# A change to a kernel

A Trainium2 kernel in Tile for eight cores. Each change is traced through the code before it is run; then its result is given, and at the end why.

## The inputs

From the reference program:

~~~python
D_MODEL = 1024
BATCH = 1
SEQ = 512
DEPTH = 1
DEC_BATCH = 1
DEC_SEQ = 2048
PAST_LEN = 128
HEAD_DIM = 64
DIFF_HEADS = D_MODEL // (4 * HEAD_DIM)
DIFF_VDIM = 2 * HEAD_DIM
DIFF_WIDTH = DIFF_HEADS * DIFF_VDIM
SWA_HEADS = D_MODEL // (2 * HEAD_DIM)
SWA_KV_HEADS = SWA_HEADS // 4
SWA_GROUP = SWA_HEADS // SWA_KV_HEADS
SWA_WIDTH = SWA_HEADS * HEAD_DIM
MIX_WIDTH = DIFF_WIDTH + SWA_WIDTH
WINDOW = 128
BLOCK = 128
QBLOCK = 128
N_EXPERTS = 16
EXPERT_FF = 1024
CAPACITY_FACTOR = 2
ROPE_THETA = 10000.0
EPS = 1e-6
W_DQ = DIFF_HEADS * 2 * HEAD_DIM
W_DK = DIFF_HEADS * 2 * HEAD_DIM
W_DV = DIFF_WIDTH
W_SQ = SWA_HEADS * HEAD_DIM
W_SK = SWA_KV_HEADS * HEAD_DIM
W_SV = SWA_KV_HEADS * HEAD_DIM
IN_WIDTH = W_DQ + W_DK + W_DV + W_SQ + W_SK + W_SV
kernel_name = "hymba_diff_band_gqa_expert_choice_encoder"
_drawn_inputs = setup_float32
def setup_float32(seed: int = 0) -> dict:
    key = jax.random.key(0)
    ks = jax.random.split(key, 24)
    f32 = jnp.float32
    nrm = lambda k, shape, s: jax.random.normal(k, shape, f32) * s
    gain = lambda k, shape: 1.0 + 0.05 * jax.random.normal(k, shape, f32)
    return {
        "x_prompt": nrm(ks[0], (BATCH, SEQ, D_MODEL), 1.0),
        "x_sample": nrm(ks[1], (DEC_BATCH, DEC_SEQ, D_MODEL), 1.0),
        "attn_norm": gain(ks[2], (DEPTH, D_MODEL)),
        "w_in": nrm(ks[3], (DEPTH, D_MODEL, IN_WIDTH), D_MODEL ** -0.5),
        "diff_q_norm": gain(ks[4], (DEPTH, HEAD_DIM)),
        "diff_k_norm": gain(ks[5], (DEPTH, HEAD_DIM)),
        "lambda_q1": nrm(ks[6], (DEPTH, HEAD_DIM), 0.1),
        "lambda_k1": nrm(ks[7], (DEPTH, HEAD_DIM), 0.1),
        "lambda_q2": nrm(ks[8], (DEPTH, HEAD_DIM), 0.1),
        "lambda_k2": nrm(ks[9], (DEPTH, HEAD_DIM), 0.1),
        "diff_subln": gain(ks[10], (DEPTH, DIFF_VDIM)),
        "swa_q_norm": gain(ks[11], (DEPTH, HEAD_DIM)),
        "swa_k_norm": gain(ks[12], (DEPTH, HEAD_DIM)),
        "swa_sink": nrm(ks[13], (DEPTH, SWA_HEADS), 0.5),
        "w_out": nrm(ks[14], (DEPTH, MIX_WIDTH, D_MODEL), MIX_WIDTH ** -0.5),
        "ffn_norm": gain(ks[15], (DEPTH, D_MODEL)),
        "w_router": nrm(ks[16], (DEPTH, D_MODEL, N_EXPERTS), D_MODEL ** -0.5),
        "w_gate": nrm(ks[17], (DEPTH, N_EXPERTS, D_MODEL, EXPERT_FF), D_MODEL ** -0.5),
        "w_up": nrm(ks[18], (DEPTH, N_EXPERTS, D_MODEL, EXPERT_FF), D_MODEL ** -0.5),
        "w_down": nrm(ks[19], (DEPTH, N_EXPERTS, EXPERT_FF, D_MODEL), EXPERT_FF ** -0.5),
    }
def setup_float32(seed=0):
    import zlib
    import numpy as np
    out = dict(_drawn_inputs(seed))
    spreads = {}
    factors = {'lambda_q1': 87.24,
     'lambda_k2': 100.924,
     'swa_q_norm': 6.672,
     'swa_k_norm': 8.0,
     'swa_sink': 8.0,
     'lambda_k1': 3.313}
    for name, (base, spread) in spreads.items():
        noise = np.random.default_rng([zlib.crc32(name.encode()), seed]).standard_normal(out[name].shape)
        drawn = base * np.exp(spread * noise) if base else spread * noise
        out[name] = __import__('jax').numpy.asarray(drawn.astype(out[name].dtype))
    for name, factor in factors.items():
        out[name] = (out[name] * factor).astype(out[name].dtype)
    return out
def setup_inputs():
    return {k: jnp.asarray(v).astype(jnp.bfloat16) for k, v in setup_float32(0).items()}
~~~

## The kernel

This version passes the check below. Parts that the changes do not touch are left out, as marked.

~~~python
import math
from contextlib import ExitStack
from itertools import chain
import numpy as np
import ml_dtypes
import concourse.bass as bass
from concourse import mybir
BF = mybir.dt.bfloat16
F32 = mybir.dt.float32
I32 = mybir.dt.int32
F32R = mybir.dt.float32r
ALU = mybir.AluOpType
ACT = mybir.ActivationFunctionType
AX = mybir.AxisListType
AXES = ("core_a", "core_b", "hbm")
NEG = -1.0e30
EPS = 1e-6
SAFE = 40.0 / 8.0
FAR = 20480.0
LAM_INIT = 0.8 - 0.6 * math.exp(0.0)
def input_shard_spec():
    return {
        "x_prompt": (None, AXES, None),
        "x_sample": (None, AXES, None),
        "w_gate": (None, AXES, None, None),
        "w_up": (None, AXES, None, None),
        "w_down": (None, AXES, None, None),
    }
def _tables():
# ... lines 30 to 34 left out
    for m in range(128):
        if m % 64 < 32:
            rot[m + 32, m] = -1.0
        else:
            rot[m - 32, m] = 1.0
    iota = np.broadcast_to(np.arange(128, dtype=f32), (128, 128))
# ... lines 41 to 51 left out
    cc = np.zeros((128, 2, 2, 7), f32)
# ... lines 53 to 64 left out
    t["cg"] = np.concatenate([rst2, drow.reshape(128, 48), qt, lt], 1).astype(f32)
    t["tloc"] = tl.astype(f32).copy()
    inv = 1.0 / (10000.0 ** (np.arange(0, 64, 2, dtype=f32) / 64))
    fr = inv[(p % 64) % 32].astype(f32)
# ... lines 69 to 88 left out
def kernel(tc, ins, outs):
    nc = tc.nc
    V, S, G, T, SY = nc.vector, nc.scalar, nc.gpsimd, nc.tensor, nc.sync
    GROUPS = [list(range(8))]
# ... lines 93 to 96 left out
    def open_pool(stack, name, bufs=1, side="left"):
        return stack.enter_context(tc.sbuf_pool(name=name, bufs=bufs, side=side, reuse_waits="tile"))
    def psA(dt=F32):
        return psum.tile([128, 1024 if dt == F32 else 2048], dt, name="psA", tag="A", bufs=2)
    def psB(dt=F32):
        return psum.tile([128, 512 if dt == F32 else 1024], dt, name="psB", tag="B", bufs=2)
    def psC(dt=F32):
        return psum.tile([128, 512 if dt == F32 else 1024], dt, name="psC", tag="C", bufs=2)
# ... lines 105 to 113 left out
    TT = [128, 128, 64]
    xin = p1.tile([128, 3, 1024], BF, name="xin")
    wo = p1.tile([128, 8, 1024], BF, name="wo")
    mixs = p1.tile([128, 4, 320], BF, name="mixs")
    mixd = p1.tile([128, 8, 160], BF, name="mixd")
    mixp = p1.tile([128, 4, 64], BF, name="mixp")
    def wtile(nm):
        return wpool.tile([128, 8, 1024], BF, name=nm, tag="w", bufs=3)
    big = [wtile("w_in0"), wtile("w_in1"), pj.tile([128, 8, 256], BF, name="w_in2")]
    def wi(k, a, n):
        return big[a // 1024][:, k, a % 1024:a % 1024 + n]
    xs, xp = ins["x_sample"], ins["x_prompt"]
    wiv = ins["w_in"][0].rearrange("(k p) c -> p k c", p=128)
    def const_h(nm):
        a = tabs[nm]
        return nc.inline_tensor(a, name="tb_" + nm), (BF if a.dtype == ml_dtypes.bfloat16 else F32), list(a.shape)
    def cload(nm, eng, pool=const):
        h, dt, shp = const_h(nm)
        tl = pool.tile(shp, dt, name="c_" + nm)
        eng.dma_start(out=tl[:], in_=h[:])
        return tl
    def cload_core(nm, pool=const):
        h, dt, shp = const_h(nm)
        tl = pool.tile(shp[1:], dt, name="c_" + nm)
        SY.dma_start(out=tl[:], in_=h[bass.ds(pid, 1)].rearrange("o p f -> (o p) f"))
        return tl
    grow = const.tile([16, 128], BF, name="grow")
    V.memset(grow[:], 0.0)
    gsub = const.tile([1, 128], BF, name="gsub")
    gnrm = const.tile([4, 64], BF, name="gnrm")
    SY.dma_start(out=xin[:, 0, :], in_=xs[0, 0:128])
    cb0 = cload("cb0", SY)
    ident, blk, rot = cb0[:, 0:128], cb0[:, 128:256], cb0[:, 256:384]
    SY.dma_start(out=xin[:, 1, :], in_=xs[0, 128:256])
    SY.dma_start(out=grow[0:8, :], in_=ins["attn_norm"][0].rearrange("(k p) -> k p", p=128))
    SY.dma_start(out=xin[0:64, 2, :], in_=xp[0])
    SY.dma_start(out=big[1][:, :, 0:512], in_=wiv[:, :, 1024:1536])
    for i, n in enumerate(["swa_k_norm", "swa_q_norm", "diff_k_norm", "diff_q_norm"]):
        SY.dma_start(out=gnrm[i:i + 1, :], in_=ins[n][0:1, :])
    SY.dma_start(out=gsub[:], in_=ins["diff_subln"][0:1, :])
    pid = SY.partition_id()
    cs = cload_core("cs", pj)
    for a, b in ((512, 1024), (0, 512)):
        SY.dma_start(out=big[a // 1024][:, :, a % 1024:a % 1024 + 512], in_=wiv[:, :, a:b])
    SY.dma_start(out=big[2][:], in_=wiv[:, :, 2048:2304])
    SY.dma_start(out=big[1][:, :, 512:1024], in_=wiv[:, :, 1536:2048])
# ... lines 160 to 162 left out
    lv = const.tile([128, 4, 64], BF, name="lv")
    for i, n in enumerate(["lambda_q1", "lambda_k1", "lambda_q2", "lambda_k2"]):
        G.dma_start(out=lv[:, i, :], in_=ins[n][0:1, :].to_broadcast([128, 64]))
    gqk = const.tile([1, 2, 64], BF, name="gqk")
    G.dma_start(out=gqk[:, 0, :], in_=ins["diff_q_norm"][0:1, :])
    G.dma_start(out=gqk[:, 1, :], in_=ins["diff_k_norm"][0:1, :])
    snk = const.tile([128, 12], BF, name="snk")
    G.dma_start(out=snk[:, 0:8], in_=ins["swa_sink"][0:1, :].to_broadcast([128, 8]))
    for x in range(2):
        V.tensor_copy(out=snk[64 * x:64 * x + 64, 8:12], in_=snk[64 * x:64 * x + 64, x:8:2])
    cf = cload("cf", G)
    jj, rst, ccnt = cf[:, 0:7], cf[:, 7:55], cf[:, 55:83]
    wr = const.tile([128, 8, 16], BF, name="wr")
    G.dma_start(out=wr[:], in_=ins["w_router"][0].rearrange("(k p) e -> p k e", p=128))
    fg = const.tile([128, 1024], BF, name="fg")
    G.dma_start(out=fg[:], in_=ins["ffn_norm"][0:1, :].to_broadcast([128, 1024]))
    base = const.tile([128, 1], F32, name="base")
    wov = ins["w_out"][0]
    W = {}
    def load_w(nm, e, tl, after=None):
        if after is not None:
            V.tensor_copy(out=tl[0:1, 0, 0:1], in_=after)
        SY.dma_start(out=tl[:], in_=ins["w_" + nm][0, e].rearrange("(k p) f -> p k f", p=128))
        W[nm, e] = tl
    epsc = const.tile([128, 1], F32, name="epsc")
    V.memset(epsc[:], EPS)
    eps2 = const.tile([128, 1], F32, name="eps2")
    V.memset(eps2[:], EPS * EPS)
    pg_ = psB(BF)
    T.transpose(out=pg_[:, 0:16], in_=grow[:], identity=ident[0:16, 0:16])
    gcol = const.tile([128, 16], F32, name="gcol")
    V.tensor_copy(out=gcol[:, 0:8], in_=pg_[:, 0:8])
    anorm = gcol[:, 0:8]
    def rsqrt(out, in_, scale, tmp):
        S.activation(out=tmp, in_=in_, func=ACT.Ln, scale=scale, bias=epsc[0:in_.shape[0]])
        S.activation(out=out, in_=tmp, func=ACT.Exp, scale=-0.5)
    ssx = pj.tile([128, 3], F32, name="ssx")
    V.memset(ssx[:], 1.0)
    rx = pj.tile([128, 3], F32, name="rx")
    tmpx = pj.tile([128, 3], F32, name="tmpx")
    xT = pj.tile([128, 8, 320], BF, name="xT")
    xL = pj.tile([128, 8, 320], BF, name="xL")
    for t in range(3):
        M = TT[t]
        ps = psB(BF).rearrange("p (k f) -> p k f", k=8)
        for k in range(8):
            T.transpose(out=ps[:, k, 0:M], in_=xin[0:M, t, 128 * k:128 * k + 128], identity=ident[0:M, 0:M])
        tm = wk.tile([128, 8, 128], F32, name="tm", bufs=2)
        V.tensor_tensor(out=tm[:, :, 0:M], in0=ps[:, :, 0:M], in1=anorm.unsqueeze(2).to_broadcast([128, 8, M]), op=ALU.mult)
        S.copy(out=xT[:, :, 128 * t:128 * t + M], in_=tm[:, :, 0:M])
        G.tensor_tensor(out=xL[:, :, 128 * t:128 * t + M], in0=tm[:, :, 0:M], in1=xT[:, :, 128 * t:128 * t + M], op=ALU.subtract)
    for t in range(3):
        M = TT[t]
        sqj = psA()
        S.activation(out=sqj[0:M, :], in_=xin[0:M, t, :], func=ACT.Square, accum_out=ssx[0:M, t:t + 1])
    rsqrt(rx[:], ssx[:], 1.0 / 1024, tmpx[:])
    ee = pj.tile([128, 3], F32, name="ee")
    S.activation(out=ee[:], in_=ssx[:], func=ACT.Identity, scale=EPS / 1024, bias=eps2[:])
    pe_ = psB()
    for t in range(3):
        M = TT[t]
        dg = wk.tile([128, 128], BF, name="dge")
        V.tensor_scalar(out=dg[:], in0=ident, scalar1=ee[:, t:t + 1], scalar2=None, op0=ALU.mult)
        T.matmul(pe_[:, 128 * t:128 * t + M], lhsT=ones, rhs=dg[:, 0:M], start=(t == 0), stop=True, skip_group_check=True)
    erow = pj.tile([128, 320], BF, name="erow")
    S.activation(out=erow[:], in_=pe_[:, 0:320], func=ACT.Copy, scale=1.0 / 128)
    def xcols(ap, t):
        return ap[:, 128 * t:128 * t + TT[t]]
    qs = att.tile([128, 8, 160], BF, name="qs")
    ks = att.tile([128, 8, 320], BF, name="ks")
    vs = att.tile([128, 8, 3, 130], BF, name="vs")
    qr = att.tile([128, 8, 160], BF, name="qr")
    kr = att.tile([128, 8, 320], BF, name="kr")
    vr = att.tile([128, 8, 3, 130], BF, name="vr")
    qp = att.tile([128, 2, 8, 160], BF, name="qp")
    kr1 = att.tile([128, 8, 320], BF, name="kr1")
    sks = att.tile([128, 320], F32, name="sks")
    svs = att.tile([128, 3, 128], BF, name="svs")
    sqp = att.tile([128, 8, 320], F32R, name="sqp")
    skd = nc.dram_tensor("skd", [12, 128, 320], F32)
    svd = nc.dram_tensor("svd", [12, 128, 384], BF)
    zt = pj.tile([128, 384], BF, name="zt")
    zf = pj.tile([128, 320], F32, name="zf")
# ... lines 246 to 255 left out
        G.dma_start(out=skd[r], in_=zf[:])
        G.dma_start(out=svd[r], in_=zt[:])
    def project(n, col, write):
# ... lines 259 to 266 left out
        sq = wk.tile([128, 320], BF, name="sq")
        S.activation(out=sq[:], in_=z[:, 0:320], func=ACT.Square)
        zc = wk.tile([128, 320], dt, name="zc" + n[0])
        zs = wk.tile([128, 320], dt, name="zs" + n[0])
        V.tensor_tensor(out=zc[:], in0=z[:, 0:320], in1=cs[:, 0:320], op=ALU.mult)
        V.tensor_tensor(out=zs[:], in0=z[:, 0:320], in1=cs[:, 320:640], op=ALU.mult)
        ps = psA()
# ... lines 274 to 277 left out
        lnt = wk.tile([128, 320], F32, name="lnt", bufs=1)
        rs = wk.tile([128, 320], F32, name="rs")
        S.activation(out=lnt[:], in_=ps[:, 0:320], func=ACT.Ln)
        S.activation(out=rs[:], in_=lnt[:], func=ACT.Exp, scale=-0.5)
        write(ps[:, 512:832], rs)
    for t in range(3):
        M = TT[t]
        ps = psB()
# ... lines 286 to 288 left out
        S.activation(out=vs[0:M, 0::2, t, 0:128], in_=pv, func=ACT.Copy, scale=rx[0:M, t:t + 1])
        V.tensor_scalar(out=vs[0:M, 1::2, t, 0:128], in0=pv, scalar1=rx[0:M, t:t + 1], scalar2=None, op0=ALU.mult)
    pg2 = psB(BF)
    T.transpose(out=pg2[0:64, 0:4], in_=gnrm[:], identity=ident[0:4, 0:4])
    T.transpose(out=pg2[:, 8:9], in_=gsub[:], identity=ident[0:1, 0:1])
    for x in range(2):
        V.tensor_copy(out=gcol[64 * x:64 * x + 64, 8:12], in_=pg2[0:64, 0:4])
    V.tensor_copy(out=gcol[:, 12:13], in_=pg2[:, 8:9])
    V.tensor_copy(out=base[:], in_=cs[:, 640:641])
    dgm, rgm = {}, {}
    for i, n in enumerate(["sk", "sq", "dk", "dq"]):
        dt = F32R if n[0] == "s" else BF
        d = const.tile([128, 128], dt, name="dg_" + n)
        r = const.tile([128, 128], dt, name="rg_" + n)
        V.tensor_scalar(out=d[:], in0=ident, scalar1=gcol[:, 8 + i:9 + i], scalar2=None, op0=ALU.mult)
        V.tensor_scalar(out=r[:], in0=rot, scalar1=gcol[:, 8 + i:9 + i], scalar2=None, op0=ALU.mult)
        dgm[n], rgm[n] = d, r
    sublng = const.tile([128, 1], F32, name="sublng")
    V.tensor_scalar(out=sublng[:], in0=gcol[:, 12:13], scalar1=1.0 - LAM_INIT, scalar2=None, op0=ALU.mult)
    for h in range(4):
        def wr_k(a, rs, h=h):
            V.tensor_tensor(out=ks[:, 2 * h, :], in0=a, in1=rs[:], op=ALU.mult)
            G.tensor_copy(out=ks[:, 2 * h + 1, :], in_=ks[:, 2 * h, :])
        project("dk", 512 + 128 * h, wr_k)
    for h in range(4):
        def wr_q(a, rs, h=h):
            for lo, hi, o in ((0, 256, 0), (256, 320, 128)):
                V.tensor_tensor(out=qs[:, 2 * h:2 * h + 2, o:o + (hi - lo) // 2],
                                in0=a[:, lo:hi].rearrange("p (x f) -> p x f", x=2),
                                in1=rs[:, lo:hi].rearrange("p (x f) -> p x f", x=2), op=ALU.mult)
        project("dq", 128 * h, wr_q)
    with tc.collective(replica_groups=GROUPS, shared_outs=[kr[:], vr[:], qr[:]], sems=3) as cc:
# ... lines 321 to 324 left out
        cc.remote_dma_broadcast_einops(qr[:], qs[:], remote_sem=s4, rearrange="R p S f -> S p R f")
        cc.wait_inc(s1, 16, acquire=[vr[:]])
        cc.wait_inc(s0, 16, acquire=[kr[:]])
        cc.wait_inc(s4, 16, acquire=[qr[:]])
    for c in range(2):
        V.tensor_copy(out=qp[64 * c:64 * c + 64, c], in_=qr[64 * c:64 * c + 64])
    for i in range(4):
        V.tensor_copy(out=kr1[64:128, 2 * i:2 * i + 2, :], in_=kr[64:128, 2 * i:2 * i + 2, :])
        V.memset(kr[64:65, 2 * i:2 * i + 2, :], 1.0)
    kc = (kr, kr1)
    for t in range(3):
        M = TT[t]
        ps = psB()
        for k in range(8):
            T.matmul(ps[0:M, 0:128], lhsT=xcols(xT[:, k, :], t), rhs=wi(k, 2176, 128), start=(k == 0), stop=(k == 7))
        S.activation(out=svs[0:M, t, :], in_=ps[0:M, 0:128], func=ACT.Copy, scale=rx[0:M, t:t + 1])
    def wr_sk(a, rs):
        V.tensor_tensor(out=sks[:].bitcast(F32R), in0=a, in1=rs[:], op=ALU.mult)
    project("sk", 2048, wr_sk)
    for j in range(4):
        def wr_sq(a, rs, j=j):
            g = j // 2
            for x in range(2):
                pr = slice(64 * x, 64 * x + 64)
                V.tensor_tensor(out=sqp[64 * g:64 * g + 64, 2 * j + x, :], in0=a[pr, :], in1=rs[pr, :], op=ALU.mult)
        project("sq", 1536 + 128 * j, wr_sq)
    with tc.collective(replica_groups=GROUPS, shared_outs=[skd[2:10], svd[2:10]], sems=2) as cc:
        s2, s3 = cc.sems
        cc.remote_dma_broadcast_einops(skd[2:10], sks[:], remote_sem=s2, repeat="R p f -> S R p f")
        cc.remote_dma_broadcast_einops(svd[2:10], svs[:].rearrange("p t f -> p (t f)"), remote_sem=s3, repeat="R p f -> S R p f")
        cc.wait_inc(s2, 16, acquire=[skd[2:10]])
        cc.wait_inc(s3, 16, acquire=[svd[2:10]])
    skw = att.tile([128, 768], F32R, name="skw")
    skp = att.tile([128, 320], F32R, name="skp")
    svw = att.tile([128, 4, 128], BF, name="svw")
    svp = att.tile([64, 5, 128], BF, name="svp")
    SY.dma_start(out=skw[:].bitcast(F32).rearrange("p (r f) -> p r f", r=3), in_=skd[bass.ds(pid + 1, 3), :, 0:256].rearrange("r p f -> p r f"))
    SY.dma_start(out=skp[:].bitcast(F32).rearrange("p (r f) -> p r f", r=5), in_=skd[bass.ds(pid, 5), :, 256:320].rearrange("r p f -> p r f"))
    SY.dma_start(out=svw[:, 0:1, :], in_=svd[bass.ds(pid + 1, 1), :, 128:256].rearrange("r p f -> p r f"))
    SY.dma_start(out=svw[:, 1:3, :], in_=svd[bass.ds(pid + 2, 1), :, 0:256].rearrange("r p (t f) -> p (r t) f", t=2))
    SY.dma_start(out=svw[:, 3:4, :], in_=svd[bass.ds(pid + 3, 1), :, 0:128].rearrange("r p f -> p r f"))
    SY.dma_start(out=svp[:], in_=svd[bass.ds(pid, 5), 0:64, 256:384].rearrange("r p f -> p r f"))
    psec.close()
    w2s = ExitStack()
    w2p = open_pool(w2s, "w2", side="right")
    wks = ExitStack()
    wk = open_pool(wks, "wka", bufs=2)
    lprod = wk.tile([128, 2, 64], F32, name="lprod", bufs=1)
    V.tensor_tensor(out=lprod[:], in0=lv[:, 0::2, :], in1=lv[:, 1::2, :], op=ALU.mult)
    lsum = const.tile([128, 2], F32, name="lsum")
    V.tensor_reduce(out=lsum[:], in_=lprod[:], axis=AX.X, op=ALU.add)
    S.activation(out=lsum[:], in_=lsum[:], func=ACT.Exp)
    nlam = const.tile([128, 1], F32, name="nlam")
    V.tensor_tensor(out=nlam[:], in0=lsum[:, 1:2], in1=lsum[:, 0:1], op=ALU.subtract)
    V.tensor_scalar(out=nlam[:], in0=nlam[:], scalar1=-LAM_INIT, scalar2=None, op0=ALU.add)
    gm = const.tile([1, 4], F32, name="gm")
    V.tensor_reduce(out=gm[:, 0:2], in_=gqk[:], axis=AX.X, op=ALU.max, apply_absolute_value=True)
    V.tensor_tensor(out=gm[:, 2:3], in0=gm[:, 0:1], in1=gm[:, 1:2], op=ALU.mult)
    gf = const.tile([1, 1], I32, name="gf")
    V.tensor_scalar(out=gf[:], in0=gm[:, 2:3], scalar1=SAFE, scalar2=None, op0=ALU.is_gt)
    unsafe = nc.values_load(gf[0:1, 0:1], min_val=0, max_val=1)
    sink = const.tile([128, 12], F32, name="sink")
    V.tensor_copy(out=sink[:], in_=snk[:])
    nsink = const.tile([128, 12], F32, name="nsink")
    V.tensor_scalar(out=nsink[:], in0=sink[:], scalar1=-1.0, scalar2=None, op0=ALU.mult)
    class Soft:
        def __init__(self, nh, so):
            self.P = wk.tile([128, 4, 384], BF, name="P")
            self.st = wk.tile([128, 4, 4], F32, name="st")
            self.nh, self.so = nh, so
        def score(self, i, ps, W):
            st = self.st
            V.tensor_reduce(out=st[:, 0, i:i + 1], in_=ps, axis=AX.X, op=ALU.max, negate=True)
            V.scalar_tensor_tensor(out=st[:, 1, i:i + 1], in0=st[:, 0, i:i + 1], scalar=0.125,
                                   in1=nsink[:, self.so + i:self.so + i + 1], op0=ALU.mult, op1=ALU.min)
            S.activation(out=self.P[:, i, 0:W], in_=ps, func=ACT.Exp, scale=0.125, bias=st[:, 1, i:i + 1], accum_out=st[:, 2, i:i + 1])
        def norm(self, W):
            st, n = self.st, self.nh
            V.tensor_tensor(out=st[:, 3, 0:n], in0=st[:, 1, 0:n], in1=sink[:, self.so:self.so + n], op=ALU.add)
            S.activation(out=st[:, 3, 0:n], in_=st[:, 3, 0:n], func=ACT.Exp)
            V.tensor_tensor(out=st[:, 2, 0:n], in0=st[:, 2, 0:n], in1=st[:, 3, 0:n], op=ALU.add)
            V.reciprocal(out=st[:, 2, 0:n], in_=st[:, 2, 0:n])
            for i in range(n):
                V.tensor_scalar(out=self.P[:, i, 0:W], in0=self.P[:, i, 0:W], scalar1=st[:, 2, i:i + 1], scalar2=None, op0=ALU.mult)
    def band_sample(b, g):
# ... lines 410 to 419 left out
        pts = wk.tile([128, 3, 4, 128], BF, name="pts")
# ... lines 421 to 432 left out
    def band_prompt(g):
        sm = Soft(2, 8 + 2 * g)
        for i in range(2):
            ps = psB()
            T.matmul(ps[:, 0:320], lhsT=ident, rhs=ms[:, 768:1088], start=True, stop=False, skip_group_check=True)
            lq = wk.tile([128, 128], F32R, name="lq")
# ... lines 439 to 443 left out
        pts = wk.tile([128, 3, 4, 128], BF, name="pts")
# ... lines 445 to 456 left out
    dos = att.tile([128, 8, 160], BF, name="dos")
    with tc.If(unsafe > 0):
        nm = wk.tile([128, 2, 10], BF, name="nm", bufs=1)
        for c in range(2):
            for j in range(10):
                mt = wk.tile([128, 2], F32, name="mt")
                lm = wk.tile([128, 128], BF, name="lm")
# ... lines 464 to 478 left out
        for c in range(2):
            pt = psB(BF)
            T.transpose(out=pt[0:10, 0:128], in_=nm[:, c, :], identity=ident)
            nr = wk.tile([16, 128], BF, name="nr")
# ... lines 483 to 495 left out
    for nm, e in (("gate", 1), ("up", 1)):
        load_w(nm, e, w2p.tile([128, 8, 1024], BF, name=nm + str(e), tag="w2", bufs=2), qp[0:1, 0, 0, 0:1])
    def finish(acc, dst):
        rec = wk.tile([128, 4], F32, name="rec")
# ... lines 500 to 503 left out
        rec2 = wk.tile([128, 2], F32, name="rec2")
        V.tensor_scalar(out=rec2[:], in0=rec[:, 1:4:2], scalar1=nlam[:], scalar2=None, op0=ALU.mult)
        o = wk.tile([128, 2, 128], F32, name="o")
        o2 = wk.tile([128, 2, 128], F32, name="o2")
# ... lines 508 to 510 left out
        o3 = wk.tile([128, 2, 128], F32, name="o3")
        G.tensor_tensor(out=o3[:], in0=o[:], in1=o[:], op=ALU.mult)
        ss = wk.tile([128, 2], F32, name="ss")
        V.tensor_reduce(out=ss[:], in_=o3[:], axis=AX.X, op=ALU.add)
        rr = wk.tile([128, 2], F32, name="rr")
        rsqrt(rr[:], ss[:], 1.0 / 128, ss[:])
        ob = wk.tile([128, 2, 128], BF, name="ob")
# ... lines 518 to 522 left out
    def diff_sample(qc):
        acc = [psC() for _ in range(2)]
        for k2 in range(8):
# ... lines 526 to 530 left out
            P = wk.tile([128, 2, 2, 256], BF, name="Pd", bufs=3)
# ... lines 532 to 539 left out
            yield
        def dst(pt):
            V.tensor_scalar(out=dos[:, 2 * qc:2 * qc + 2, 0:128], in0=pt[:, 0:2, :], scalar1=sublng[:], scalar2=None, op0=ALU.mult)
        finish(acc, dst)
    def diff_prompt():
        acc = [psC() for _ in range(2)]
        for r2 in range(4):
# ... lines 547 to 550 left out
            P = wk.tile([128, 2, 2, 256], BF, name="Pd", bufs=3)
# ... lines 552 to 559 left out
            yield
        def dst(pt):
            for q in range(2):
                V.tensor_scalar(out=dos[:, 4 * q:4 * q + 4, 128:160], in0=pt[:, q, :].rearrange("p (r f) -> p r f", r=4),
                                scalar1=sublng[:], scalar2=None, op0=ALU.mult)
# ... lines 565 to 572 left out
    with tc.collective(replica_groups=GROUPS, shared_outs=[mixd[:]], sems=1) as cc:
        cc.remote_dma_broadcast_einops(mixd[:], dos[:], remote_sem=cc.sems[0], rearrange="R p S f -> S p R f")
        cc.wait_inc(cc.sems[0], 16, acquire=[mixd[:]])
    wks.close()
    asec.close()
    rs1 = ExitStack()
    r1 = open_pool(rs1, "r1", side="right")
    x2 = r1.tile([128, 3, 1024], F32, name="x2")
    hb = r1.tile([128, 3, 1028], BF, name="hb")
    affs = r1.tile([128, 3, 16], F32, name="affs")
    affr = r1.tile([128, 8, 3, 2], F32, name="affr")
    hd = nc.dram_tensor("hd", [8, 320, 1028], BF)
# ... lines 585 to 589 left out
    for t in range(3):
        M = TT[t]
        ps = psA()
        for kk in (4, 5, 6, 7, 0, 1, 2, 3):
            if kk < 4:
                l = mixd[:, 2 * kk + t, 0:128] if t < 2 else mixp[:, kk, :]
            else:
                l = xcols(mixs[:, kk - 4, :], t)
            for n in range(2):
                T.matmul(ps[0:M, 512 * n:512 * n + 512], lhsT=l, rhs=wo[:, kk, 512 * n:512 * n + 512], start=(kk == 4), stop=(kk == 3))
        V.tensor_tensor(out=x2[0:M, t, :], in0=ps[0:M, :], in1=xin[0:M, t, :], op=ALU.add)
        sj = wk2.tile([128, 1024], BF, name="sj")
        st = wk2.tile([128, 4], F32, name="st2")
        S.activation(out=sj[0:M, :], in_=x2[0:M, t, :], func=ACT.Square, accum_out=st[0:M, 0:1])
        rsqrt(st[0:M, 2:3], st[0:M, 0:1], 1.0 / 1024, st[0:M, 1:2])
        V.scalar_tensor_tensor(out=hb[0:M, t, 0:1024], in0=x2[0:M, t, :], scalar=st[0:M, 2:3], in1=fg[0:M, :], op0=ALU.mult, op1=ALU.mult)
        pt = psB(BF).rearrange("p (k f) -> p k f", k=8)
        for k in range(8):
            T.transpose(out=pt[:, k, 0:M], in_=hb[0:M, t, 128 * k:128 * k + 128], identity=ident[0:M, 0:M])
        hT = wk2.tile([128, 8, 128], BF, name="hT")
        S.copy(out=hT[:, :, 0:M], in_=pt[:, :, 0:M])
        pl = psC()
        for k in range(8):
            T.matmul(pl[0:M, 0:16], lhsT=hT[:, k, 0:M], rhs=wr[:, k, :], start=(k == 0), stop=(k == 7))
        sl = wk2.tile([128, 4], F32, name="sl")
        V.tensor_reduce(out=sl[0:M, 0:1], in_=pl[0:M, 0:16], axis=AX.X, op=ALU.max, negate=True)
        ej = wk2.tile([128, 16], F32, name="ej")
        S.activation(out=ej[0:M, :], in_=pl[0:M, 0:16], func=ACT.Exp, bias=sl[0:M, 0:1], accum_out=sl[0:M, 1:2])
        S.activation(out=sl[0:M, 2:3], in_=sl[0:M, 1:2], func=ACT.Ln)
        V.tensor_scalar(out=affs[0:M, t, :], in0=pl[0:M, 0:16], scalar1=sl[0:M, 0:1], scalar2=sl[0:M, 2:3], op0=ALU.add, op1=ALU.subtract)
    with tc.collective(replica_groups=GROUPS, shared_outs=[affr[:]], sems=1) as cc:
        cc.remote_dma_broadcast_einops(affr[:], affs[:], remote_sem=cc.sems[0], rearrange="R p t (S e) -> S p R t e", sizes={"e": 2})
        cc.wait_inc(cc.sems[0], 16, acquire=[affr[:]])
    V.tensor_copy(out=hb[:, :, 1024:1026], in_=affr[:, 0:3, 0, :])
    with tc.collective(replica_groups=GROUPS, shared_outs=[hd[:]], sems=1) as cc:
        for t in range(3):
            M = TT[t]
            cc.remote_dma_broadcast_einops(hd[:, 128 * t:128 * t + M, :], hb[0:M, t, :], remote_sem=cc.sems[0], repeat="R p f -> S R p f")
        cc.wait_inc(cc.sems[0], 48, acquire=[hd[:]])
    wk2s.close()
    p1s.close()
    fs = ExitStack()
    main = open_pool(fs, "main")
    wk2 = open_pool(fs, "wk3", bufs=2)
    VV = main.tile([128, 2, 24], F32, name="VV")
    for e in range(2):
        V.tensor_copy(out=VV[:, e, 0:16].rearrange("p (r t) -> p r t", t=2), in_=affr[:, :, 0:2, e])
        V.tensor_copy(out=VV[:, e, 16:24], in_=affr[:, :, 2, e])
    th = main.tile([128, 2, 2], F32, name="th")
    V.memset(th[:], -128.0)
    cand = main.tile([128, 4, 7], F32, name="cand")
    cv = cand[:].rearrange("p (e s) j -> p e s j", e=2)
    cmp = main.tile([128, 2, 7, 24], BF, name="cmp")
    cnt = main.tile([128, 2, 2, 7], F32, name="cnt")
    kk_ = main.tile([128, 2, 2], F32, name="kk_")
    thv = th[:].rearrange("p e s -> p (e s)")
    SEQ = ((0, 16), (16, 24))
    for rd in range(7):
# ... lines 648 to 650 left out
        for s, (a, b) in enumerate(SEQ):
            V.tensor_tensor(out=cmp[:, :, :, a:b], in0=VV[:, :, a:b].unsqueeze(2).to_broadcast([128, 2, 7, b - a]),
                            in1=cv[:, :, s, :].unsqueeze(3).to_broadcast([128, 2, 7, b - a]), op=ALU.is_ge)
        pc = psB()
        T.matmul(pc[:, 0:336], lhsT=ones, rhs=cmp[:].rearrange("p a b c -> p (a b c)"), start=True, stop=True)
        pcv = pc[:, 0:336].rearrange("p (e j c) -> p e j c", e=2, j=7)
# ... lines 657 to 661 left out
    mask = main.tile([128, 2, 24], F32, name="mask")
# ... lines 663 to 665 left out
    mb = main.tile([128, 48], BF, name="mb")
    V.tensor_copy(out=mb[:], in_=mf)
    pc = psB()
    T.matmul(pc[:, 0:48], lhsT=ones, rhs=mb[:], start=True, stop=True)
    T.matmul(pc[:, 64:112], lhsT=upper, rhs=mb[:], start=True, stop=True)
    inc = main.tile([128, 48], F32, name="inc")
# ... lines 672 to 674 left out
    pos = main.tile([128, 2, 24], F32, name="pos")
    V.scalar_tensor_tensor(out=pos[:].rearrange("p e c -> p (e c)"), in0=inc[:], scalar=1.0, in1=mf, op0=ALU.add, op1=ALU.mult)
    V.tensor_scalar(out=pos[:], in0=pos[:], scalar1=-1.0, scalar2=None, op0=ALU.add)
    lo1 = main.tile([128, 2, 16], F32, name="lo1")
    V.tensor_scalar(out=lo1[:], in0=pos[:, :, 0:16], scalar1=128.0, scalar2=None, op0=ALU.is_ge)
    V.scalar_tensor_tensor(out=pos[:, :, 0:16], in0=lo1[:], scalar=-128.0, in1=pos[:, :, 0:16], op0=ALU.mult, op1=ALU.add)
    pay = main.tile([128, 2, 24, 3], F32, name="pay")
    for i in range(2):
        V.tensor_copy(out=pay[:, :, :, i], in_=gidt[:, 24 * i:24 * i + 24].unsqueeze(1).to_broadcast([128, 2, 24]))
    S.activation(out=pay[:, :, :, 2], in_=VV[:], func=ACT.Exp)
    pay2 = main.tile([128, 2, 16, 2, 3], BF, name="pay2")
    payp = main.tile([128, 2, 8, 3], BF, name="payp")
# ... lines 687 to 690 left out
    scol = main.tile([128, 2, 3, 2], F32, name="scol")
    V.memset(scol[:], 0.0)
    gidi = main.tile([128, 2, 3], I32, name="gidi")
    xe = [main.tile([128, 8, 320], BF, name="xe%d" % e) for e in range(2)]
    hdf = hd[:].rearrange("r t d -> (r t) d")
    for e in range(2):
        pq = psC()
        for c in range(16):
            oh = wk2.tile([128, 128], BF, name="oh", bufs=6)
            V.tensor_scalar(out=oh[:], in0=iota, scalar1=pos[:, e, c:c + 1], scalar2=None, op0=ALU.is_equal)
            T.matmul(pq[:, 0:6], lhsT=oh[:], rhs=pay2[:, e, c].rearrange("p u f -> p (u f)"), start=(c == 0), stop=(c == 15))
        pq2 = psC()
        for c in range(8):
            oh = wk2.tile([128, 128], BF, name="oh", bufs=6)
            V.tensor_scalar(out=oh[:, 0:64], in0=iota[:, 0:64], scalar1=pos[:, e, 16 + c:17 + c], scalar2=None, op0=ALU.is_equal)
            T.matmul(pq2[0:64, 0:3], lhsT=oh[:, 0:64], rhs=payp[:, e, c, :], start=(c == 0), stop=(c == 7))
        raw = wk2.tile([128, 3, 3], F32, name="raw")
        V.tensor_copy(out=raw[:, 0:2, :], in_=pq[:, 0:6].rearrange("p (u f) -> p u f", u=2))
        V.tensor_copy(out=raw[0:64, 2, :], in_=pq2[0:64, 0:3])
        for (p_, u0, u1) in ((128, 0, 2), (64, 2, 3)):
            V.tensor_tensor(out=scol[0:p_, e, u0:u1, 0], in0=raw[0:p_, u0:u1, 0], in1=raw[0:p_, u0:u1, 1], op=ALU.add)
            V.tensor_copy(out=scol[0:p_, e, u0:u1, 1], in_=raw[0:p_, u0:u1, 2])
        emp = wk2.tile([128, 3], F32, name="emp")
        V.tensor_scalar(out=emp[:], in0=scol[:, e, :, 0], scalar1=0.0, scalar2=FAR, op0=ALU.is_equal, op1=ALU.mult)
        V.scalar_tensor_tensor(out=scol[:, e, :, 0], in0=scol[:, e, :, 0], scalar=-64.0, in1=emp[:], op0=ALU.add, op1=ALU.add)
        V.tensor_scalar(out=gidi[:, e, :], in0=scol[:, e, :, 0], scalar1=2559.0, scalar2=None, op0=ALU.min)
        for u, n in enumerate((128, 128, 64)):
            xg = wk2.tile([128, 1028], BF, name="xg", bufs=4)
            G.indirect_dma_start(out=xg[0:n, :], out_offset=None, in_=hdf,
                                 in_offset=bass.IndirectOffsetOnAxis(ap=gidi[0:n, e, u:u + 1], axis=0))
            pt = psB(BF).rearrange("p (k f) -> p k f", k=8)
            for k in range(8):
                T.transpose(out=pt[:, k, 0:n], in_=xg[0:n, 128 * k:128 * k + 128], identity=ident[0:n, 0:n])
            (V.tensor_copy if u % 2 == 0 else S.copy)(out=xe[e][:, :, 128 * u:128 * u + n], in_=pt[:, :, 0:n])
    load_w("down", 1, wtile("down1"))
    idr = main.tile([128, 8, 6], F32, name="idr")
    ids = main.tile([128, 6], F32, name="ids")
    V.tensor_copy(out=ids[:], in_=scol[:, :, :, 0].rearrange("p e t -> p (e t)"))
    with tc.collective(replica_groups=GROUPS, shared_outs=[idr[:]], sems=1) as cc:
        cc.remote_dma_broadcast_einops(idr[:], ids[:], remote_sem=cc.sems[0], repeat="R p f -> S p R f")
        cc.wait_inc(cc.sems[0], 16, acquire=[idr[:]])
    cg = cload("cg", S, main)
    rst2, drow, qt, lt = cg[:, 0:48], cg[:, 48:96], cg[:, 96:100], cg[:, 100:104]
    tloc = cload("tloc", S, main)
    idl = main.tile([128, 2, 8, 3], F32, name="idl")
    V.tensor_scalar(out=idl[:], in0=idr[:].rearrange("p r (e u) -> p e r u", e=2), scalar1=base[:], scalar2=None, op0=ALU.subtract)
    lts = main.tile([128, 2, 5, 16], BF, name="lts")
    V.memset(lts[:], 0.0)
    for e in range(2):
        for i, tau in enumerate((0.0, 128.0, 256.0)):
            V.tensor_scalar(out=lts[:, e, i, :].rearrange("p (r u) -> p r u", u=2), in0=idl[:, e, :, 0:2], scalar1=tau, scalar2=None, op0=ALU.is_lt)
        for i, tau in enumerate((256.0, 320.0)):
            V.tensor_scalar(out=lts[:, e, 3 + i, 0:16:2], in0=idl[:, e, :, 2], scalar1=tau, scalar2=None, op0=ALU.is_lt)
    pc2 = psB()
    T.matmul(pc2[:, 0:160], lhsT=ones, rhs=lts[:].rearrange("p e i c -> p (e i c)"), start=True, stop=True)
    cl = main.tile([128, 2, 5, 8], F32, name="cl")
    V.tensor_reduce(out=cl[:], in_=pc2[:, 0:160].rearrange("p (e i r u) -> p e i r u", e=2, i=5, u=2), axis=AX.X, op=ALU.add)
    ln_ = main.tile([128, 2, 3, 8], F32, name="ln_")
    st_ = main.tile([128, 2, 3, 8], F32, name="st_")
# ... lines 750 to 753 left out
    li = main.tile([128, 2, 3, 8], F32, name="li")
    lnf, lif, stf = [x[:].rearrange("p e t r -> p (e t r)") for x in (ln_, li, st_)]
    V.tensor_tensor_scan(out=lif, data0=rst2, data1=lnf, initial=0.0, op0=ALU.mult, op1=ALU.add)
    lp = main.tile([128, 2, 3, 8], F32, name="lp")
# ... lines 758 to 761 left out
    ls = main.tile([128, 2, 3, 8], F32, name="ls")
    V.tensor_copy(out=ls[:, :, :, 0:1], in_=st_[:, :, :, 0:1])
    V.tensor_tensor(out=ls[:, :, :, 1:8], in0=st_[:, :, :, 1:8], in1=st_[:, :, :, 0:7], op=ALU.subtract)
    over = main.tile([1, 4], F32, name="over")
    overi = main.tile([1, 1], I32, name="overi")
# ... lines 767 to 771 left out
    lpt = main.tile([128, 2, 4, 8], F32, name="lpt")
    lst = main.tile([128, 2, 4, 8], F32, name="lst")
    tot = main.tile([128, 2, 4], F32, name="tot")
    for dst_, src_ in ((lpt, lp), (lst, ls), (tot, li)):
        f = (lambda x, sl, t: x[sl, :, t]) if dst_ is not tot else (lambda x, sl, t: x[sl, :, t, 7])
        g_ = (lambda x, sl, t: x[sl, :, t])
        for sl, k, t in ((slice(0, 128), 0, 0), (slice(0, 128), 1, 1), (slice(0, 64), 2, 0), (slice(64, 128), 2, 1), (slice(0, 128), 3, 2)):
            V.tensor_copy(out=g_(dst_, sl, k), in_=f(src_, sl, t))
    boff = main.tile([128, 4], F32, name="boff")
    V.tensor_scalar(out=boff[:], in0=lt, scalar1=base[:], scalar2=None, op0=ALU.add)
    def list_rows(pool, q, lp_, ls_, tot_, shape):
        a = pool.tile([128] + shape + [8], F32, name="lra")
        V.tensor_tensor(out=a[:], in0=q.unsqueeze(len(shape) + 1).to_broadcast([128] + shape + [8]), in1=lp_, op=ALU.is_ge)
        V.tensor_tensor(out=a[:], in0=a[:], in1=ls_, op=ALU.mult)
        rw = pool.tile([128] + shape, F32, name="lrw")
        V.tensor_reduce(out=rw[:], in_=a[:], axis=AX.X, op=ALU.add)
        V.tensor_tensor(out=rw[:], in0=rw[:], in1=q, op=ALU.add)
        ri = pool.tile([128] + shape, I32, name="lri")
        V.tensor_scalar(out=ri[:], in0=rw[:], scalar1=2559.0, scalar2=None, op0=ALU.min)
        pen = pool.tile([128] + shape, F32, name="lpen")
# ... lines 792 to 794 left out
    qb = main.tile([128, 2, 4], F32, name="qb")
# ... lines 796 to 798 left out
    pb = main.tile([128, 2, 4], F32, name="pb")
    for e in range(2):
        V.tensor_tensor(out=pb[:, e, :], in0=lpen[:, e, :], in1=boff[:], op=ALU.subtract)
    def pick(pool, e, ri, off):
        xg = pool.tile([128, RW], BF, name="yg", bufs=4)
        G.indirect_dma_start(out=xg[:], out_offset=None, in_=yd[e][:].rearrange("r t d -> (r t) d"),
                             in_offset=bass.IndirectOffsetOnAxis(ap=ri, axis=0))
        ix = pool.tile([128, 1], F32, name="yix", bufs=4)
        V.scalar_tensor_tensor(out=ix[:], in0=xg[:, 1024:1025], scalar=off, in1=xg[:, 1025:1026], op0=ALU.add, op1=ALU.add)
        oc = pool.tile([128, 128], BF, name="yoc", bufs=4)
        V.tensor_scalar(out=oc[:], in0=tloc[:], scalar1=ix[:], scalar2=None, op0=ALU.is_equal)
        return xg, oc
    def spread(ps, M, parts):
        for i, (xg, oc, sl) in enumerate(parts):
            for n in range(2):
                T.matmul(ps[0:M, 512 * n:512 * n + 512], lhsT=oc[sl, 0:M], rhs=xg[sl, 512 * n:512 * n + 512],
                         start=(i == 0), stop=(i == len(parts) - 1))
    ALL, LO, HI = slice(0, 128), slice(0, 64), slice(64, 128)
    RW = 1028
    yd = [nc.dram_tensor("yd%d" % e, [8, 320, RW], BF) for e in range(2)]
    SLOT = (128, 128, 64)
    yo = main.tile([128, 3, 1024], BF, name="yo")
    def combine(e, t, put):
        ps = psA()
        if t == 2:
            parts = [pick(main, e, lri[:, e, 3:4], pb[:, e, 3:4]) + (ALL,)]
        else:
            if (e, "tail") not in tails:
                tails[e, "tail"] = pick(main, e, lri[:, e, 2:3], pb[:, e, 2:3])
            parts = [pick(main, e, lri[:, e, t:t + 1], pb[:, e, t:t + 1]) + (ALL,), tails[e, "tail"] + ((LO, HI)[t],)]
        spread(ps, TT[t], parts)
        put(ps)
    tails = {}
    for e in range(2):
        hh = main.tile([128, 8, 320], BF, name="hh", tag="hh", bufs=2)
        for f in range(8):
            pg = psB()
            pu = psC()
            for k in range(8):
                T.matmul(pg[:, 0:320], lhsT=W["gate", e][:, k, 128 * f:128 * f + 128], rhs=xe[e][:, k, :], start=(k == 0), stop=(k == 7))
            for k in range(8):
                T.matmul(pu[:, 0:320], lhsT=W["up", e][:, k, 128 * f:128 * f + 128], rhs=xe[e][:, k, :], start=(k == 0), stop=(k == 7))
            sg = wk2.tile([128, 320], BF, name="sg")
            S.activation(out=sg[:], in_=pg[:, 0:320], func=ACT.Silu)
            V.tensor_tensor(out=hh[:, f, :], in0=pu[:, 0:320], in1=sg[:], op=ALU.mult)
        ye = main.tile([128, 3, RW], BF, name="ye", tag="ye", bufs=2)
        idc = wk2.tile([128, 3, 2], F32, name="idc")
        idi = wk2.tile([128, 3, 2], I32, name="idi")
        V.tensor_copy(out=idi[:, :, 0], in_=scol[:, e, :, 0])
        V.tensor_scalar(out=idi[:, :, 1], in0=idi[:, :, 0], scalar1=63, scalar2=None, op0=ALU.bitwise_and)
        V.tensor_copy(out=idc[:], in_=idi[:])
        V.tensor_copy(out=ye[:, :, 1025], in_=idc[:, :, 1])
        V.tensor_tensor(out=ye[:, :, 1024], in0=idc[:, :, 0], in1=idc[:, :, 1], op=ALU.subtract)
        V.memset(ye[:, :, 1026:RW], 0.0)
        for u in (2, 0, 1):
            M = SLOT[u]
            ps = psA()
            for f in range(8):
                for n in range(2):
                    T.matmul(ps[0:M, 512 * n:512 * n + 512], lhsT=hh[:, f, 128 * u:128 * u + M], rhs=W["down", e][:, f, 512 * n:512 * n + 512],
                             start=(f == 0), stop=(f == 7))
            V.tensor_scalar(out=ye[0:M, u, 0:1024], in0=ps[0:M, :], scalar1=scol[0:M, e, u, 1:2], scalar2=None, op0=ALU.mult)
        with tc.collective(replica_groups=GROUPS, shared_outs=[yd[e][:]], sems=1) as cc:
            for u in (2, 0, 1):
                n = SLOT[u]
                cc.remote_dma_broadcast_einops(yd[e][:, 128 * u:128 * u + n, :], ye[0:n, u, :], remote_sem=cc.sems[0], repeat="R p f -> S R p f")
            cc.wait_inc(cc.sems[0], 48, acquire=[yd[e][:]])
        if e == 0:
            for t in (2, 0, 1):
                def put(ps, t=t):
                    V.tensor_tensor(out=x2[0:TT[t], t, :], in0=ps[0:TT[t], :], in1=x2[0:TT[t], t, :], op=ALU.add)
                combine(0, t, put)
    toolong = nc.values_load(overi[0:1, 0:1], min_val=0, max_val=1)
    with tc.If(toolong > 0):
        for e in range(2):
            for t in range(3):
                for k in range(7 if t < 2 else 3):
                    q1 = wk2.tile([128, 1], F32, name="q1")
                    V.tensor_scalar(out=q1[:], in0=qt[:, 0:1], scalar1=float((192 if t < 2 else 128) + 128 * k), scalar2=None, op0=ALU.add)
                    ri, pen = list_rows(wk2, q1[:], lp[:, e, t:t + 1, :], ls[:, e, t:t + 1, :], li[:, e, t, 7:8], [1])
                    kt = t if t < 2 else 3
                    V.tensor_tensor(out=pen[:], in0=pen[:], in1=boff[:, kt:kt + 1], op=ALU.subtract)
                    xg, oc = pick(wk2, e, ri[:], pen[:])
                    ps = psA()
                    spread(ps, TT[t], [(xg, oc, ALL)])
                    V.tensor_tensor(out=x2[0:TT[t], t, :], in0=ps[0:TT[t], :], in1=x2[0:TT[t], t, :], op=ALU.add)
    fin = [wtile("fin0"), w2p.tile([128, 8, 1024], BF, name="fin1", tag="w2", bufs=2), wtile("fin2")]
    osv = outs[1][0].rearrange("(r t p) d -> t p r d", r=8, t=2)
    for t in (2, 0, 1):
        M = TT[t]
        def put(ps, t=t, M=M):
            V.tensor_tensor(out=yo[0:M, t, :], in0=ps[0:M, :], in1=x2[0:M, t, :], op=ALU.add)
        combine(1, t, put)
        with tc.collective(replica_groups=GROUPS, shared_outs=[fin[t][0:M]], sems=1) as cc:
            cc.remote_dma_broadcast_einops(fin[t][0:M], yo[0:M, t, :], remote_sem=cc.sems[0], repeat="R p f -> S p R f")
            cc.wait_inc(cc.sems[0], 16, acquire=[fin[t][0:M]])
        SY.dma_start(out=osv[t] if t < 2 else outs[0][0].rearrange("(r p) d -> p r d", r=8), in_=fin[t][0:M])
# ... lines 896 to 900 left out
~~~

## The check

Each version is built for the chip and then run in the instruction-level simulator with its race detector on. The run must end, and the outputs must be finite and agree with the reference within bounds. A version can fail by a data race, a semaphore race, a deadlock, NaN or inf, wrong values, a read of memory that it has not written, or a refusal by the build. The simulator fills memory that was never written with NaN and refuses most reads of bytes that still belong to an earlier tile. Tile gives a tile its slot at its first write; tiles of one tag take their slots in the order in which the code first writes them, while other ready work may be reordered; a deadlock over slots is found when the kernel is built.

## Change 1, to the kernel above

~~~diff
--- before.py
+++ after.py
@@ -5,6 +5,8 @@
 import ml_dtypes
 import concourse.bass as bass
 from concourse import mybir
+from concourse.libnrt import PhysicalAddress, get_dma_mask_from_physical
+from concourse.replica_groups import logical_to_physical_core_id
 BF = mybir.dt.bfloat16
 F32 = mybir.dt.float32
 I32 = mybir.dt.int32
@@ -692,6 +694,7 @@
     V.memset(scol[:], 0.0)
     gidi = main.tile([128, 2, 3], I32, name="gidi")
     xe = [main.tile([128, 8, 320], BF, name="xe%d" % e) for e in range(2)]
+    XO = (0, 192, 128)
     hdf = hd[:].rearrange("r t d -> (r t) d")
     for e in range(2):
         pq = psC()
@@ -721,7 +724,7 @@
             pt = psB(BF).rearrange("p (k f) -> p k f", k=8)
             for k in range(8):
                 T.transpose(out=pt[:, k, 0:n], in_=xg[0:n, 128 * k:128 * k + 128], identity=ident[0:n, 0:n])
-            (V.tensor_copy if u % 2 == 0 else S.copy)(out=xe[e][:, :, 128 * u:128 * u + n], in_=pt[:, :, 0:n])
+            (V.tensor_copy if u % 2 == 0 else S.copy)(out=xe[e][:, :, XO[u]:XO[u] + n], in_=pt[:, :, 0:n])
     load_w("down", 1, wtile("down1"))
     idr = main.tile([128, 8, 6], F32, name="idr")
     ids = main.tile([128, 6], F32, name="ids")
@@ -831,16 +834,6 @@
     tails = {}
     for e in range(2):
         hh = main.tile([128, 8, 320], BF, name="hh", tag="hh", bufs=2)
-        for f in range(8):
-            pg = psB()
-            pu = psC()
-            for k in range(8):
-                T.matmul(pg[:, 0:320], lhsT=W["gate", e][:, k, 128 * f:128 * f + 128], rhs=xe[e][:, k, :], start=(k == 0), stop=(k == 7))
-            for k in range(8):
-                T.matmul(pu[:, 0:320], lhsT=W["up", e][:, k, 128 * f:128 * f + 128], rhs=xe[e][:, k, :], start=(k == 0), stop=(k == 7))
-            sg = wk2.tile([128, 320], BF, name="sg")
-            S.activation(out=sg[:], in_=pg[:, 0:320], func=ACT.Silu)
-            V.tensor_tensor(out=hh[:, f, :], in0=pu[:, 0:320], in1=sg[:], op=ALU.mult)
         ye = main.tile([128, 3, RW], BF, name="ye", tag="ye", bufs=2)
         idc = wk2.tile([128, 3, 2], F32, name="idc")
         idi = wk2.tile([128, 3, 2], I32, name="idi")
@@ -850,19 +843,45 @@
         V.tensor_copy(out=ye[:, :, 1025], in_=idc[:, :, 1])
         V.tensor_tensor(out=ye[:, :, 1024], in0=idc[:, :, 0], in1=idc[:, :, 1], op=ALU.subtract)
         V.memset(ye[:, :, 1026:RW], 0.0)
-        for u in (2, 0, 1):
+        we = wk2
+        def up(c0, c1):
+            for f in range(8):
+                pg = psB()
+                pu = psC()
+                for k in range(8):
+                    T.matmul(pg[:, c0:c1], lhsT=W["gate", e][:, k, 128 * f:128 * f + 128], rhs=xe[e][:, k, c0:c1], start=(k == 0), stop=(k == 7))
+                for k in range(8):
+                    T.matmul(pu[:, c0:c1], lhsT=W["up", e][:, k, 128 * f:128 * f + 128], rhs=xe[e][:, k, c0:c1], start=(k == 0), stop=(k == 7))
+                sg = we.tile([128, 320], BF, name="sg")
+                S.activation(out=sg[:, c0:c1], in_=pg[:, c0:c1], func=ACT.Silu)
+                V.tensor_tensor(out=hh[:, f, c0:c1], in0=pu[:, c0:c1], in1=sg[:, c0:c1], op=ALU.mult)
+        def down(u, halves):
             M = SLOT[u]
             ps = psA()
-            for f in range(8):
-                for n in range(2):
-                    T.matmul(ps[0:M, 512 * n:512 * n + 512], lhsT=hh[:, f, 128 * u:128 * u + M], rhs=W["down", e][:, f, 512 * n:512 * n + 512],
-                             start=(f == 0), stop=(f == 7))
-            V.tensor_scalar(out=ye[0:M, u, 0:1024], in0=ps[0:M, :], scalar1=scol[0:M, e, u, 1:2], scalar2=None, op0=ALU.mult)
+            for h in range(halves):
+                lo, hi = h * 1024 // halves, (h + 1) * 1024 // halves
+                for f in range(8):
+                    for n in range(lo, hi, 512):
+                        T.matmul(ps[0:M, n:n + 512], lhsT=hh[:, f, XO[u]:XO[u] + M], rhs=W["down", e][:, f, n:n + 512],
+                                 start=(f == 0), stop=(f == 7))
+                V.tensor_scalar(out=ye[0:M, u, lo:hi], in0=ps[0:M, lo:hi], scalar1=scol[0:M, e, u, 1:2], scalar2=None, op0=ALU.mult)
+        if e == 0:
+            up(0, 320)
+            down(2, 1)
+            down(0, 1)
+            down(1, 1)
+        else:
+            up(0, 192)
+            down(0, 1)
+            down(2, 1)
+            up(192, 320)
+            down(1, 2)
         with tc.collective(replica_groups=GROUPS, shared_outs=[yd[e][:]], sems=1) as cc:
-            for u in (2, 0, 1):
+            sends = [(2, 0, RW), (0, 0, RW), (1, 0, RW)] if e == 0 else [(0, 0, RW), (2, 0, RW), (1, 0, 512), (1, 512, RW)]
+            for u, lo, hi in sends:
                 n = SLOT[u]
-                cc.remote_dma_broadcast_einops(yd[e][:, 128 * u:128 * u + n, :], ye[0:n, u, :], remote_sem=cc.sems[0], repeat="R p f -> S R p f")
-            cc.wait_inc(cc.sems[0], 48, acquire=[yd[e][:]])
+                cc.remote_dma_broadcast_einops(yd[e][:, 128 * u:128 * u + n, lo:hi], ye[0:n, u, lo:hi], remote_sem=cc.sems[0], repeat="R p f -> S R p f")
+            cc.wait_inc(cc.sems[0], 16 * len(sends), acquire=[yd[e][:]])
         if e == 0:
             for t in (2, 0, 1):
                 def put(ps, t=t):
@@ -884,15 +903,27 @@
                     V.tensor_tensor(out=x2[0:TT[t], t, :], in0=ps[0:TT[t], :], in1=x2[0:TT[t], t, :], op=ALU.add)
     fin = [wtile("fin0"), w2p.tile([128, 8, 1024], BF, name="fin1", tag="w2", bufs=2), wtile("fin2")]
     osv = outs[1][0].rearrange("(r t p) d -> t p r d", r=8, t=2)
-    for t in (2, 0, 1):
-        M = TT[t]
-        def put(ps, t=t, M=M):
-            V.tensor_tensor(out=yo[0:M, t, :], in0=ps[0:M, :], in1=x2[0:M, t, :], op=ALU.add)
-        combine(1, t, put)
-        with tc.collective(replica_groups=GROUPS, shared_outs=[fin[t][0:M]], sems=1) as cc:
-            cc.remote_dma_broadcast_einops(fin[t][0:M], yo[0:M, t, :], remote_sem=cc.sems[0], repeat="R p f -> S p R f")
-            cc.wait_inc(cc.sems[0], 16, acquire=[fin[t][0:M]])
-        SY.dma_start(out=osv[t] if t < 2 else outs[0][0].rearrange("(r p) d -> p r d", r=8), in_=fin[t][0:M])
+    with tc.collective(replica_groups=GROUPS, shared_outs=[fin[t][0:TT[t]] for t in range(3)], sems=3) as cc:
+        for t in (2, 0, 1):
+            M = TT[t]
+            def put(ps, t=t, M=M):
+                V.tensor_tensor(out=yo[0:M, t, :], in0=ps[0:M, :], in1=x2[0:M, t, :], op=ALU.add)
+            combine(1, t, put)
+            orow = osv[t] if t < 2 else outs[0][0].rearrange("(r p) d -> p r d", r=8)
+            for arm in tc.SwitchCoreId([mybir.EngineType.Pool]):
+                rank = arm.logical % 8
+                phys = [logical_to_physical_core_id(arm.logical - rank + r, arm.node_id_4) for r in range(8)]
+                masks = [get_dma_mask_from_physical(x, phys[0]) for x in phys]
+                if rank == 0:
+                    if t == 2:
+                        cc.wait_entry_barrier(synchronizes=[fin[x][0:TT[x]] for x in range(3)])
+                    cc.wait_inc(cc.sems[t], sum(bin(m).count("1") for m in masks[1:]), acquire=[fin[t][0:M]])
+                else:
+                    first = PhysicalAddress.from_phys(phys[0], node_id=arm.node_id_4)
+                    cc.remote_dma(fin[t][0:M, rank, :], yo[0:M, t, :], remote_sem=cc.sems[t], pid=first.pnc, routing_id=first.rid,
+                                  dma_engine_mask=masks[rank])
+            SY.dma_start(out=orow[:, 0], in_=yo[0:M, t, :])
+            SY.dma_start(out=orow[:, 1:8], in_=fin[t][0:M, 1:8])
     rs1.close()
     w2s.close()
     fs.close()
~~~

### Trace

1. Hunks in the diff's order.
   - Two imports: `PhysicalAddress` with `get_dma_mask_from_physical`, and `logical_to_physical_core_id`.
   - `XO = (0, 192, 128)`: column starts of slots u = 0, 1, 2 inside `xe[e]`.
   - The gather copies write `xe[e]` at `XO[u]` instead of `128 * u`.
   - The gate/up loop moves after the `ye` id columns and becomes `up(c0, c1)`, touching psB, psC, `sg`, `hh`.
   - The down loop becomes `down(u, halves)`, touching psA, `hh`, `ye`, `W["down", e]`.
   - The `yd[e]` collective sends three pieces for e = 0 and four for e = 1, and waits for `16 * len(sends)`.
   - The final gather becomes one collective with three semaphores. Ranks 1 to 7 send to rank 0, and the output leaves in two DMAs from `yo` and `fin`.

2. Does the new column order cover `xe` exactly once? Slot 0 has n = 128 at 0:128, slot 2 has n = 64 at 128:192, slot 1 has n = 128 at 192:320. The union is 0:320 with no overlap. `down` reads `hh[:, f, XO[u]:XO[u] + M]` with the same starts, so rows of `ye[:, u]` still match `scol[:, e, u, 1]`. The permutation is consistent.

3. Does `up` read columns before they are written? For e = 1, `up(0, 192)` writes `hh` 0:192 for f = 0..7. `down(0, 1)` reads 0:128 and `down(2, 1)` reads 128:192. `up(192, 320)` then writes the rest, and `down(1, 2)` reads 192:320. Each `sg` read uses the same `c0:c1` that Silu just wrote. In PSUM, fp32 columns 192:320 are bytes 768 to 1280 of one 2 KiB bank. The gate group uses a psB tile and the up group a psC tile, so their accumulation groups do not share a bank.

4. Does `down(1, 2)` disturb a half being evacuated? h = 0 gives columns 0:512, the first bank of the psA tile; h = 1 gives 512:1024, the second. Each has one loop trip in n and its own `start=(f == 0)`. By the Trainium skill's PSUM page, `first_mm` clears bits only in its own bank and quadrants, so the second half leaves the first alone. VectorE reads one bank while TensorE writes the other. With halves = 1, the n loop gives 0 and 512 as before.

5. Are the id columns and new names sound? `ye` columns 1024 to 1027 are written before the sends; columns 0:1024 come from `down`. `up` and `down` close over the current `e`, `hh`, `ye` and are called in the same trip. `we` is `wk2`. Only ordering between independent tags `ye` and `hh` changes.

6. Does the `yd` count add up? The replaced code waited for 48 over three broadcasts, 16 each. e = 0 still gives 3 × 16 = 48. e = 1 has four sends, 64. Pieces for u = 1 are columns 0:512 and 512:1028 of rows 128:256, and u = 0, 2 cover rows 0:128 and 256:320. Every element is sent once, after its producer in code order.

7. Are the `fin` slots available early enough? All three are now shared outputs from the start of one collective. `fin1` takes a "w2" slot after expert 1's gate or up weights; `fin0` and `fin2` take "w" slots. Their last weight readers are the `up` and `down` calls, all earlier in code. `combine(1, ...)` needs `yd[1]` and psA, neither waiting on `fin`. No cycle appears.

8. Does rank 0's semaphore wait fit its senders? Seven ranks each issue one `remote_dma` with `masks[rank]` on `cc.sems[t]`, and rank 0 waits for the popcount of `masks[1:]`. Three semaphores separate t = 2, 0, 1, so an early tile t = 0 cannot satisfy the wait for t = 2. Rank 0 sends nothing, and it calls `wait_entry_barrier` at the first trip, t = 2. How the builder places the barrier in the sender arms is not printed; no mismatch is visible in the counts.

9. Who writes the bytes that `SY.dma_start(out=orow[:, 1:8], in_=fin[t][0:M, 1:8])` reads? This line stands outside the `for arm` switch, so every core executes it.
   - Rank 0, t = 2: senders 1..7 write `fin[2][0:64, rank, :]`, and the wait with `acquire=[fin[t][0:M]]` precedes the DMA. Columns 1:8 are written; column 0 is not read, as `orow[:, 0]` comes from `yo`. This core is sound, for t = 0 and 1 likewise.
   - Rank 3, t = 2: its arm takes the `else` branch and issues `cc.remote_dma(fin[t][0:M, rank, :], ...)` with `pid=first.pnc` and `routing_id=first.rid`, where `first` is rank 0's core. Nothing is aimed at rank 3's own `fin`.

10. Does any other line fill `fin` on ranks 1 to 7? The removed `remote_dma_broadcast_einops(fin[t][0:M], yo[...], repeat="R p f -> S p R f")` delivered all eight rows to every core, and the removed `wait_inc(..., 16)` waited for them there. Both are gone. `fin` comes from `wtile("fin0")`, the "w2" tile and `wtile("fin2")`, with no memset or load. The one remaining `acquire=[fin[t][0:M]]` is inside the `rank == 0` branch.

11. What do those bytes hold on rank 3? The slots held weights such as gate, up or down. No write under the name `fin` occurs on that core before the DMA reads partitions 0:64, rows 1..7, of 1024 bf16 each. The bytes still belong to an earlier tile, which the simulator refuses. Were the read allowed, rank 3's output rows 1..7 would carry weights, and row 0 would carry rank 3's `yo` instead of rank 0's. Whether outputs of cores other than the first are compared is not shown.

12. Is there a second hazard around `yo`? Each t has its own `yo[:, t, :]`, written once by `put` and read by the remote send and the local DMA. Nothing overwrites it afterwards, so this place is clean.

13. Weighing. The column permutation, split accumulation, send counts and rank 0's gather hold. The unconditional `fin` read on ranks 1 to 7 is reached on every schedule and has no writer there, starting with t = 2. Wrong values on those cores would only be the consequence if the read were tolerated. The forecast is a refused read of stale tile bytes; the remaining doubt is whether the tool marks `fin` as owned through `shared_outs` on all cores and only the first core's outputs count.

Verdict before the run: it reads memory that it has not written, or goes out of bounds (chance of passing: 36 in 100).

### Result

The version read memory that it had not written, or went out of bounds.

~~~text
concourse.bass_interp.WorkerFailure: Worker process crashed during simulation: 2 (exit code 1), 3 (exit code 1), 4 (exit code 1), 5 (exit code 1), 8 (exit code 1)
Worker 2 raised RuntimeError: Attempt to read data for sbuf tensor fin2_4320 (id: 728) accessed memory that's potentially conflicting with
- down0_1080 (line 123, id: 188)
(The other workers' errors are in this exception's `raised`, and on stderr.)
~~~

## Why change 1 failed

Another version passed the same check. Against the failing version:

~~~diff
--- before.py
+++ after.py
@@ -901,7 +901,9 @@
                     ps = psA()
                     spread(ps, TT[t], [(xg, oc, ALL)])
                     V.tensor_tensor(out=x2[0:TT[t], t, :], in0=ps[0:TT[t], :], in1=x2[0:TT[t], t, :], op=ALU.add)
-    fin = [wtile("fin0"), w2p.tile([128, 8, 1024], BF, name="fin1", tag="w2", bufs=2), wtile("fin2")]
+    fin = [wtile("fin0"), main.tile([128, 8, 1024], BF, name="fin1"), wtile("fin2")]
+    for t in range(3):
+        G.memset(fin[t][0:TT[t]].bitcast(F32), 0.0)
     osv = outs[1][0].rearrange("(r t p) d -> t p r d", r=8, t=2)
     with tc.collective(replica_groups=GROUPS, shared_outs=[fin[t][0:TT[t]] for t in range(3)], sems=3) as cc:
         for t in (2, 0, 1):
~~~

The failing line is `SY.dma_start(out=orow[:, 1:8], in_=fin[t][0:M, 1:8])`. It stands after the `for arm` switch, so all eight cores run it. The only writes to `fin` are the `cc.remote_dma` calls in the `else` branch, aimed at rank 0 through `pid=first.pnc`. A core of rank 1 to 7 receives none of them, and the change removed `remote_dma_broadcast_einops(fin[t][0:M], ...)`, which had filled all eight rows everywhere.

The loop starts at t = 2, so `fin2` is read first: 64 partitions, rows 1 to 7. Its bytes still belong to `down0`, as the message names for worker 2. The join after the arms pads the announced count on ranks 1 to 7 up to the largest over the arms, which is rank 0's, so the read is ordered there too; a padded count brings no data.

In the repair, `G.memset(fin[t][0:TT[t]].bitcast(F32), 0.0)` gives every core a local write under `fin`'s name. On rank 0, the opening of the collective, which names `fin` in `shared_outs`, stands between it and the sends. The memset silences the check: ranks 1 to 7 still send out zeros. Moving `fin1` to `main` is not explained by this message.

The rule comes from the stated check and the message. A chip would likely only copy old weights into outputs of ranks 1 to 7; rank 0's rows are written. Not run.

The trace in hindsight. The forecast was right. Steps 9 to 11 decided it: the output DMA lies outside the switch, all senders aim at rank 0, and no printed line fills `fin` on ranks 1 to 7. The message confirms the t = 2 tile and an old weight as the earlier owner. Step 11's open doubt, whether outputs of other cores are compared, is likely settled: the passing version sends zeros for rows 1 to 7 there and still passes. Step 8's doubt about the barrier in the sender arms was a gap, not a fault, as the passing version keeps those lines. The message lists workers 2, 3, 4, 5 and 8, without saying how workers map to ranks or why the others are absent.

To carry over. When a broadcast becomes a gather to one core, check each later read of the receive buffer on the cores that receive nothing: a DMA read like this one, outside the rank switch and executed on all cores, needs a local write of the bytes it reads on each of those cores under that tile's name, or must not run on them.
